# A change to a kernel

A Trainium2 kernel in raw Bass. Each change is traced through the code before it is run; then its result is given, and at the end why.

## The inputs

From the reference program:

~~~python
D_MODEL = 1024
BATCH = 1
SEQ = 1024
DEPTH = 1
D_MIX = D_MODEL
D_LRU = D_MIX // 2
LRU_BLOCKS = 8
LRU_BLOCK = D_LRU // LRU_BLOCKS
LRU_C = 8.0
CONV_W = 4
CONV_LEFT = 2
N_ATT_HEADS = 4
D_ATT = D_MIX - D_LRU
HEAD_DV = D_ATT // N_ATT_HEADS
HEAD_DK = HEAD_DV // 2
QK_W = N_ATT_HEADS * 2 * HEAD_DK
D_IN_PROJ = 2 * D_LRU + 2 * QK_W + D_ATT
SPLITS = [D_LRU, 2 * D_LRU, 2 * D_LRU + QK_W, 2 * D_LRU + 2 * QK_W]
N_BUCKETS = 32
MAX_DISTANCE = 128
Q_BLOCK = 128
N_EXPERTS = 16
EC_FACTOR = 2
D_FF_EXPERT = D_MODEL
EPS = 1e-6
D_PLE = 256
D_MIX_2 = 2 * D_MODEL
D_SSM = D_MIX_2 // 2
D_CONF = D_MIX_2 - D_SSM
SSM_HEAD_DIM = 64
SSM_HEADS = D_SSM // SSM_HEAD_DIM
SSM_GROUPS = 2
SSM_HPG = SSM_HEADS // SSM_GROUPS
SSM_STATE = 128
SSM_CONV_K = 4
CHUNK = 128
CONF_K = 31
LN_EPS = 1e-5
RMS_EPS = 1e-5
COLS = (D_SSM,
        D_SSM,
        SSM_GROUPS * SSM_STATE,
        SSM_GROUPS * SSM_STATE,
        SSM_HEADS,
        2 * D_CONF,
        D_CONF)
def setup_inputs(seed=0):
    out = dict(first_inputs(seed))
    for name, value in second_inputs(seed + 1).items():
        if name != "x":
            out[name + "_2"] = value
    return out
def setup_inputs(seed=0):
    import zlib
    import numpy as np
    out = dict(_drawn_inputs(seed))
    spreads = {}
    factors = {'lru_b_a': 2.707,
     'g_q': 8.0,
     'g_k': 8.0,
     'lambda_qk': 4.237,
     'g_attn_out': 6.791,
     'rel_bias': 4.001,
     'g_norm2': 3.363}
    for name, (base, spread) in spreads.items():
        noise = np.random.default_rng([zlib.crc32(name.encode()), seed]).standard_normal(out[name].shape)
        drawn = base * np.exp(spread * noise) if base else spread * noise
        out[name] = jnp.asarray(drawn.astype(out[name].dtype))
    for name, factor in factors.items():
        out[name] = (out[name] * factor).astype(out[name].dtype)
    return out
~~~

## The kernel

This version passes the check below. Parts that the changes do not touch are left out, as marked.

~~~python
import math
import numpy as np
import concourse.bass as bass
from concourse import mybir
from contextlib import ExitStack
F32 = mybir.dt.float32
F32R = mybir.dt.float32r
U32 = mybir.dt.uint32
ALU = mybir.AluOpType
ACT = mybir.ActivationFunctionType
AX = mybir.AxisListType
P = 128
D = 1024
S = 1024
KD = D // P
NT = S // P
HALF = 512
EPS = 1e-6
NLRU = 4
HEADS = 4
DK = 64
# ... lines 22 to 33 left out
NU = 3
# ... lines 35 to 40 left out
def program(nc, A, one_hot, out):
# ... lines 42 to 50 left out
    def cols(w, c0, n=HALF):
# ... lines 52 to 56 left out
    U_IN = len(units)
# ... lines 58 to 85 left out
    with ctx:
# ... lines 87 to 89 left out
        def sem(name, kept=False):
            s = nc.alloc_semaphore(name=name)
            if not kept:
                first_block_sems.append(s)
            return s
# ... lines 95 to 100 left out
        def rounded(name, first, shape):
            return nc.alloc_sbuf_tensor_at(name, shape, F32R, offset=ARENA + first * 4096)
        ident = sb("ident", [P, P])
# ... lines 104 to 110 left out
        Q = ctx.enter_context(nc.psum_tensor("Q", [P, 8, HALF], F32))
        def tiles(first, count=1, width=1024):
            a = arena[:, first * 1024:first * 1024 + count * width]
            return a.rearrange("p (k n) -> p k n", k=count) if count > 1 else a
        def bank2(pair):
            return Q[:, 2 * pair:2 * pair + 2, :].rearrange("p a b -> p (a b)")
        at = [0]
# ... lines 118 to 142 left out
        eps_col = small_cols(1)
# ... lines 144 to 146 left out
        VROWS = 42
# ... lines 148 to 168 left out
        def g_link(ins):
            counts["g"] += 1
            ins.then_inc(g_done, 1)
            nc.gpsimd.wait_ge(g_done, counts["g"])
# ... lines 173 to 295 left out
        def feature_parts(f):
            s, c0 = (U_IN + f // 4) % NU, P * (f % 4)
# ... lines 298 to 323 left out
        with nc.Block() as block:
            @block.sync
            def _(sync):
# ... lines 327 to 334 left out
                for d in range(2):
                    for g, name in enumerate(("lru_w_a", "lru_w_x")):
                        for half in range(2):
                            src = A[name][0, d].rearrange("(b two) c n -> two c b n", two=2)[half]
                            sync.dma_start(gate_w[DK * half:DK * half + DK, 2 * d + g], src).then_inc(gate_in, 16)
                send_units(sync, U_GATE1 + NU)
            @block.gpsimd
            def _(pool):
# ... lines 343 to 347 left out
                nc.gpsimd.memset(eps_col, EPS).then_inc(consts, 1)
# ... lines 349 to 355 left out
            def _(pe):
# ... lines 357 to 376 left out
                def feature(f):
# ... lines 378 to 381 left out
                    for half in range(2):
                        at = slice(HALF * half, HALF * half + HALF)
# ... lines 384 to 400 left out
                def early(f, k):
# ... lines 402 to 404 left out
                    for half in range(2):
                        at = slice(HALF * half, HALF * half + HALF)
                        ins = three(Q[:, 2 * f + half, :], high[:, k], low[:, k],
                                    h1_high[:, k, at], h1_low[:, k, at], k == 0, k == KD - 1)
# ... lines 409 to 412 left out
                nc.tensor.transpose(Q[:, 7, 0:4 * KD], row_stack, ident[0:4 * KD, 0:4 * KD]).then_inc(row_tr, 1)
# ... lines 414 to 447 left out
                for t in range(NT):
                    n = 32 + t
                    pair_free(pe, n)
                    for k in range(KD):
# ... lines 452 to 454 left out
                        at = slice(P * t, P * t + P)
                        ins = three(Q[:, 2 * (n % 4), :], h1_high[:, k, at], h1_low[:, k, at],
# ... lines 457 to 459 left out
            def _(dve):
# ... lines 461 to 464 left out
                def add_rows(half):
                    at = slice(KD // 2 * half, KD // 2 * half + KD // 2)
                    made, rows, raw = (a.rearrange("p (s k) -> p s k", s=2)[:, :, at]
# ... lines 468 to 470 left out
                    v_link(nc.vector.tensor_tensor(made, raw, rows, ALU.add))
                    v_link(nc.vector.scalar_tensor_tensor(made[:, 1], made[:, 1], 1.0, row_cols[:, 2 * KD:][:, at],
                                                          ALU.add, ALU.mult))
                def scaled(k):
                    nc.vector.tensor_scalar(h_whole[:, k], hT[:, k], mod_cols[:, KD + k:KD + k + 1],
                                            mod_cols[:, k:k + 1], ALU.mult, ALU.add).then_inc(h_scaled, 1)
                def h_rest(k):
                    dve.wait_ge(h1_high_ready, k + 1)
                    nc.vector.tensor_tensor(h1_low[:, k], h_whole[:, k], h1_high[:, k].bitcast(F32), ALU.subtract)\
                        .then_inc(h1_low_ready, 1)
                def in_rest(f):
                    dve.wait_ge(in_high_ready, f + 1)
                    src, high, low = feature_parts(f) if f < FEATURES else v_parts(f - FEATURES)
                    nc.vector.tensor_tensor(low, src, high.bitcast(F32), ALU.subtract).then_inc(in_low_ready, 1)
                def copy_x(m):
                    dve.wait_ge(proj_mm, m + 1)
                    nc.vector.tensor_copy(x_lru[:, m, LEFT:LEFT + S], bank2(m)).then_inc(proj_v, 1)
                def conv(m):
                    dve.wait_ge(proj_v, m + 1)
                    for j in range(TAPS):
                        w = conv_w[:, NLRU * j + m:NLRU * j + m + 1]
                        if j == 0:
                            ins = nc.vector.tensor_scalar(xc[:, m], x_lru[:, m, 0:S], w, conv_b[:, m:m + 1],
                                                          ALU.mult, ALU.add)
                        else:
                            ins = nc.vector.scalar_tensor_tensor(xc[:, m], x_lru[:, m, j:j + S], w, xc[:, m],
                                                                 ALU.mult, ALU.add)
# ... lines 498 to 500 left out
                def recurrence(j):
                    m, d = divmod(j, 2)
                    dve.wait_ge(gates_ready, j + 1)
                    dve.wait_ge(xc_ready, m + 1)
                    nc.vector.scalar_tensor_tensor(t_r, t_r, 1.0, t_t, ALU.add, ALU.mult).then_inc(ratio_ready, 1)
# ... lines 506 to 508 left out
                    if d == 0:
                        v_link(nc.vector.tensor_tensor_scan(y_fwd, t_a, t_i, 0.0, ALU.mult, ALU.add))
                    else:
                        v_link(nc.vector.tensor_tensor_scan(t_t[:, ::-1], t_a[:, ::-1], t_i[:, ::-1], 0.0,
                                                            ALU.mult, ALU.add))
                        v_link(nc.vector.tensor_tensor(t_t, y_fwd, t_t, ALU.add))
# ... lines 515 to 521 left out
                for t in range(NT):
                    dve.wait_ge(rstd_ready, t + 1)
                    v_link(nc.vector.reciprocal(rstd[:, t:t + 1], rstd[:, t:t + 1]))
# ... lines 525 to 557 left out
                v_link(nc.vector.tensor_tensor(m_, m_, p_, ALU.add))
# ... lines 559 to 562 left out
                v_link(nc.vector.memset(x_lru[:, :, LEFT + S:], 0.0))
# ... lines 564 to 584 left out
            def _(act):
                def h_first(k):
                    act.wait_ge(h_scaled, k + 1)
                    nc.scalar.activation(h1_high[:, k], h_whole[:, k], ACT.Copy).then_inc(h1_high_ready, 1)
                def in_first(f):
# ... lines 590 to 598 left out
                    nc.scalar.activation(high, src, ACT.Copy).then_inc(in_high_ready, 1)
                def evacuate(f):
# ... lines 601 to 604 left out
                    else:
                        nc.scalar.activation(qk[:, f - 8], bank2(n % 4), ACT.Copy).then_inc(proj_s, 1)
                def gates(j):
                    m, d = divmod(j, 2)
                    if j:
                        act.wait_ge(v_done, lru_level[j - 1])
                    for g, dst in enumerate((t_r, t_i)):
# ... lines 612 to 614 left out
                        nc.scalar.activation(dst, bank2(n % 4), ACT.Sigmoid, bias=lru_b[:, b0:b0 + 1])\
                            .then_inc(proj_s, 1)
                    act.wait_ge(proj_s, 3 * j + 3)
                    c0 = NLRU * d + m
                    nc.scalar.activation(t_a, t_r, ACT.Exp, scale=c8[:, c0:c0 + 1])
                    nc.scalar.activation(t_t, t_r, ACT.Tanh, scale=c8n[:, c0:c0 + 1])
                    nc.scalar.activation(t_r, t_r, ACT.Exp, scale=c16[:, c0:c0 + 1]).then_inc(gates_ready, 1)
# ... lines 622 to 626 left out
                def read_turn(t):
                    act.wait_ge(tr_mm, t + 1)
                    nc.scalar.activation(hT[:, :, P * t:P * t + P],
                                         bank2(t % 2).rearrange("p (k n) -> p k n", k=KD), ACT.Copy)\
                        .then_inc(tr_odd, 1)
                act.wait_ge(consts, 2)
                for t in range(NT):
                    if t % 2 == 0:
                        act.wait_ge(x_in[t // 2], 16)
                    nc.scalar.activation(tiles(24), x_sb[:, t], ACT.Square, accum_out=ssq[:, t:t + 1])\
                        .then_inc(ssq_ready, 1)
                    act.wait_ge(ssq_ready, t + 1)
                    nc.scalar.activation(rstd[:, t:t + 1], ssq[:, t:t + 1], ACT.Sqrt, bias=eps_col, scale=1.0 / D)\
# ... lines 640 to 655 left out
                nc.scalar.activation(e_, e_, ACT.Exp, scale=-1.0).then_inc(lam_exp, 1)
                for f in (5, 6):
                    in_first(f)
                for j in range(STEPS):
# ... lines 660 to 663 left out
                    nc.scalar.activation(t_r, t_r, ACT.Sqrt).then_inc(root_ready, 1)
# ... lines 665 to 673 left out
        bias_near = [tiles(14 + h // 2)[:, HALF * (h % 2):HALF * (h % 2) + HALF] for h in range(HEADS)]
        bias_all = arena[:, 16 * 1024:16 * 1024 + HEADS * BIAS_W].rearrange("p (h n) -> p h n", h=HEADS)
        hot_in, table_ready = sem("hot_in"), sem("table_ready")
        near_mm, near_ready = sem("near_mm"), sem("near_ready")
        bias_sent, bias_in = sem("bias_sent"), sem("bias_in")
# ... lines 679 to 693 stand in the diff
        ylru_high_ready, ylru_low_ready = sem("ylru_high_ready", kept=True), sem("ylru_low_ready", kept=True)
        def y_rest(dve, m):
# ... lines 696 to 702 stand in the diff
        part_ready = sem("part_ready", kept=True)
        row_mm = sem("row_mm", kept=True)
        mod_added = sem("mod_added")
        scale_made = sem("scale_made", kept=True)
        def mod_half(u):
            return mod_rows[u - u % 2][:, HALF * (u % 2):HALF * (u % 2) + HALF]
        with nc.Block() as block:
# ... lines 710 to 716 left out
            def _(pool):
                def choose(a, base, pattern, per_row):
                    ins = nc.gpsimd.affine_select(out=a, in_=a, compare_op=ALU.is_equal, fill=0.0, base=base,
                                                  pattern=pattern, channel_multiplier=per_row)
                    ins.then_inc(masks, 1)
                    made.append(1)
# ... lines 723 to 735 stand in the diff
                pool.wait_ge(bias_sent, 16 * HEADS)
                for h in range(HEADS):
                    skewed = bias_rows[h, P:].rearrange("(p n) -> p n", n=HALF - 1)[:, 0:NEAR]
                    pool.dma_start(bias_all[:, h, 6 * P:6 * P + NEAR], skewed).then_inc(bias_in, 16)
                pool.wait_ge(bias_in, 16 * HEADS)
            @block.tensor
            def _(pe):
# ... lines 743 to 749 left out
                def next_vector(i):
                    row_product(i)
                    if i < 5:
                        mod_product(pe, unit(pe, U_GATE1 + i + 1), 5)
                def sums(g):
# ... lines 755 to 781 stand in the diff
                    for h in range(HEADS):
                        nc.tensor.matmul(Q[:, h, :], table_bc[:, h], hot, start=True, stop=True).then_inc(near_mm, 1)
                mod_product(pe, unit(pe, U_GATE1), 5)
                pe.wait_ge(lam_ready, 1)
# ... lines 786 to 800 stand in the diff
                    act.wait_ge(mod_mm, 5 + i)
                    if i:
                        act.wait_ge(row_mm, i)
                    nc.scalar.activation(part_sb, Q[:, 5, :], ACT.Copy).then_inc(part_ready, 1)
                def square(n):
                    if n >= 2:
                        act.wait_ge(sum_mm, n - 1)
# ... lines 808 to 829 stand in the diff
                    nc.scalar.activation(y_high[m][:], y_lru[:, m], ACT.Copy).then_inc(ylru_high_ready, 1)
# ... lines 831 to 841 stand in the diff
                high_rows(1)
                part(5)
            @block.vector
            def _(dve):
                def added(i):
                    m = mod_half(4 + i)
                    dve.wait_ge(row_mm, i + 1)
                    nc.vector.tensor_tensor(m, Q[:, 4, :], m, ALU.add).then_inc(mod_added, 1)
                for h in range(HEADS):
                    ins = nc.vector.tensor_scalar_mul(table_bc[:, h], table_h[0:NB, h:h + 1].broadcast_to((NB, P)), -1.0)
                ins.then_inc(table_ready, 1)
                nc.vector.tensor_tensor(lam_pr[0:DK, 0:2], lam_in[0:DK].rearrange("p (a b) -> p a b", b=2)[:, :, 0],
                                        lam_in[0:DK].rearrange("p (a b) -> p a b", b=2)[:, :, 1],
                                        ALU.mult).then_inc(lam_ready, 1)
                nc.vector.tensor_scalar_mul(qk_gain[:, 0:1], qk_gain[:, 0:1], -DK ** -0.5)
# ... lines 857 to 867 stand in the diff
                                                   bank2(3 * (n % 2)), ALU.mult, ALU.mult).then_inc(qk_normed, 1)
                dve.wait_ge(lam_e, 1)
                v_link(nc.vector.tensor_tensor(lam[:, 0:1], lam_pr[:, 2:3], lam_pr[:, 3:4], ALU.subtract))
                v_link(nc.vector.tensor_scalar_add(lam[:, 0:1], lam[:, 0:1], LAM_INIT))
                v_link(nc.vector.tensor_scalar_mul(lam[:, 1:2], lam[:, 0:1], -1.0))
                for h in range(HEADS):
                    dve.wait_ge(near_mm, h + 1)
# ... lines 875 to 901 stand in the diff
        wT = [tiles(0).rearrange("p (k n) -> p k n", k=NT), tiles(1).rearrange("p (k n) -> p k n", k=NT)]
        score_mm = sem("score_mm")
        max_ready = sem("max_ready")
        exp_ready = sem("exp_ready")
        w_row = sem("w_row")
# ... lines 907 to 912 left out
        W1_EARLY = rounded("out_high1", 10, [P, KD // 2, HALF])
# ... lines 914 to 918 left out
        def out_first(act, n, k):
            act.wait_ge(w_ready[(U_OUT + n) % NU], unit_level(U_OUT + n))
            src, high, _ = out_parts(n, k)
            nc.scalar.activation(high, src, ACT.Copy).then_inc(out_high_ready, 1)
        def out_rest(dve, n, k):
            dve.wait_ge(out_high_ready, KD * n + k + 1)
            src, high, low = out_parts(n, k)
            nc.vector.tensor_tensor(low, src, high.bitcast(F32), ALU.subtract).then_inc(out_low_ready, 1)
        SPLIT_AT = 20
        nc.clear_and_free_semaphores(early_sems)
        with nc.Block() as block:
            @block.tensor
            def _(pe):
                def scores(i):
                    h, t = divmod(i, NT)
                    for j in range(2):
                        if i:
                            pe.wait_ge(max_ready, 2 * (i - 1) + j + 1)
                        rows = slice(DK * j, DK * j + DK)
# ... lines 938 to 942 left out
                def values(i):
                    h, t = divmod(i, NT)
# ... lines 945 to 951 left out
                def turn_weights(i):
# ... lines 953 to 955 left out
                    for k in range(NT):
                        ins = nc.tensor.transpose(Q[:, 4 + k // 4, P * (k % 4):P * (k % 4) + P],
                                                  score[i % 3][0][:, P * k:P * k + P], ident[:])
# ... lines 959 to 968 left out
            def _(dve):
                def maxima(i):
                    h, t = divmod(i, NT)
                    bias = bias_all[:, h, P * (NT - 1 - t):P * (NT - 1 - t) + S]
                    for j in range(2):
# ... lines 974 to 977 left out
                        nc.vector.tensor_tensor_reduce(out=score[i % 3][j], in0=bank2(j), in1=bias, scale=1.0,
                                                       scalar=3.0e38, op0=ALU.add, op1=ALU.min,
                                                       accum_out=nmx[:, c:c + 1]).then_inc(max_ready, 1)
                def weights(i):
# ... lines 982 to 985 left out
                    v_link(nc.vector.reciprocal(rl[:, r:r + 2], lsum[:, c:c + 2]))
# ... lines 987 to 989 left out
                    nc.vector.scalar_tensor_tensor(p0, p1, share, p0, ALU.mult, ALU.add).then_inc(w_row, 1)
# ... lines 991 to 999 left out
            def _(act):
                def evacuate(i):
# ... lines 1002 to 1004 left out
                    nc.scalar.activation(wT[i % 2], bank2(2).rearrange("p (k n) -> p k n", k=NT), ACT.Copy)\
                        .then_inc(wT_ready, 1)
                def output(i):
                    h, t = divmod(i, NT)
                    act.wait_ge(pv_mm, i + 1)
                    over_sum = rl[:, 2 * (i % 4):2 * (i % 4) + 1]
                    nc.scalar.activation(o_rows[:, h, t], Q[:, 6 + i % 2, 0:P], ACT.Copy, scale=over_sum)
                    if i:
                        act.wait_ge(o_ready, i)
                    nc.scalar.activation(o_square, Q[:, 6 + i % 2, 0:P], ACT.Square, scale=over_sum,
                                         accum_out=o_ssq[:, i:i + 1]).then_inc(o_ready, 1)
                for i in range(TURNS):
                    for j in range(2):
# ... lines 1018 to 1021 left out
                        nc.scalar.activation(score[i % 3][j], score[i % 3][j], ACT.Exp, bias=nmx[:, c:c + 1], scale=-1.0,
                                             accum_out=lsum[:, c:c + 1]).then_inc(exp_ready, 1)
# ... lines 1024 to 1036 left out
        att_high, att_low = rounded("att_high", 28, [P, HEADS, S]), rounded("att_low", 24, [P, HEADS, S])
# ... lines 1038 to 1074 left out
        def ple(pe, i):
            t, n = divmod(i, 2)
# ... lines 1077 to 1082 left out
        def keep_ple(act, i):
            t, n = divmod(i, 2)
            act.wait_ge(ple_mm, i + 1)
            nc.scalar.activation(ple_stage[i], Q[:, PLE_BANKS[i % 4], :], ACT.Copy).then_inc(ple_kept, 1)
# ... lines 1087 to 1089 left out
        with nc.Block() as block:
# ... lines 1091 to 1114 left out
            def _(pe):
                def three(n, t, k):
                    bank, at = Q[:, (NT * n + t) % 4, :], slice(P * t, P * t + P)
                    _, w_high, w_low = out_parts(n, k)
                    high, low = (y_high[k][:], y_low[:, k]) if k < NLRU else (att_high[:, k - NLRU], att_low[:, k - NLRU])
                    nc.tensor.matmul(bank, high[:, at], w_high, start=k == 0, stop=False)
                    nc.tensor.matmul(bank, high[:, at], w_low, start=False, stop=False)
                    return nc.tensor.matmul(bank, low[:, at], w_high, start=False, stop=k == KD - 1)
# ... lines 1123 to 1131 left out
                def turn_heads(h):
# ... lines 1133 to 1135 left out
                    for t in range(NT):
                        ins = nc.tensor.transpose(Q[:, 4 + 2 * (h % 2) + t // 4, P * (t % 4):P * (t % 4) + P],
                                                  o_rows[:, h, t], ident[:])
                    ins.then_inc(att_tr, 1)
                def turn(t):
# ... lines 1141 to 1145 left out
                    for k in range(KD):
                        ins = nc.tensor.transpose(Q[:, 4 + k // 4, P * (k % 4):P * (k % 4) + P],
                                                  h2[t % 4][:, P * k:P * k + P], ident[:])
# ... lines 1149 to 1206 left out
                nc.tensor.transpose(Q[:, 6, E:2 * E], best_f, ident[0:E, 0:E]).then_inc(top_tr, 1)
            @block.scalar
            def _(act):
                nc.scalar.activation(o_inv, o_ssq, ACT.Sqrt, bias=eps_col, scale=1.0 / P).then_inc(osq_ready, 1)
                for m in range(2, NLRU):
                    nc.scalar.activation(y_high[m][:], y_lru[:, m], ACT.Copy).then_inc(ylru_high_ready, 1)
# ... lines 1213 to 1234 left out
                nc.scalar.activation(pT[:, 0], bank2(1), ACT.Copy).then_inc(pT_ready, 1)
# ... lines 1236 to 1242 left out
                for i in range(2):
# ... lines 1244 to 1246 left out
                    nc.scalar.activation(late_part, Q[:, 0, :], ACT.Copy).then_inc(part_ready, 1)
# ... lines 1248 to 1260 left out
            def _(dve):
# ... lines 1262 to 1299 left out
                nc.vector.scalar_tensor_tensor(SCALE2, SCALE2, 1.0, gain2, ALU.add, ALU.mult).then_inc(scale_made, 1)
# ... lines 1301 to 1303 left out
                for t in range(NT):
# ... lines 1305 to 1312 left out
                    nc.vector.tensor_tensor(h2[t % 4], h2[t % 4], SHIFT2, ALU.add).then_inc(h2_ready, 1)
# ... lines 1314 to 1318 left out
                nc.vector.tensor_tensor(aff, raw, top.broadcast_to((P, 2, HT, E)), ALU.subtract).then_inc(shifted, 1)
# ... lines 1320 to 1338 left out
                nc.vector.tensor_tensor(best_f, best_f, late_f, ALU.add).then_inc(top_ready, 1)
# ... lines 1340 to 1455 left out
        FOLD = S // GROUPS
# ... lines 1457 to 1462 left out
        def split_of2(i):
            if chunks[i][0] == "dt":
                return dt_w[:], w2_high[i % 2][:, :, 0:SH], w2_high[i % 2][:, :, SH:2 * SH]
            u, c0 = chunk_of(chunks[i])
# ... lines 1467 to 1510 left out
        def product2(pe, n, i, k, halves):
            if chunks[i][0] == "dt":
                high, low, rows = w2_high[i % 2][:, :, 0:SH], w2_high[i % 2][:, :, SH:2 * SH], slice(0, SH)
            else:
                u, c0 = chunk_of(chunks[i])
# ... lines 1516 to 1523 left out
        def high_part2(act, i):
# ... lines 1525 to 1530 left out
            nc.scalar.activation(high, src, ACT.Copy).then_inc(split_high, 1)
        def low_part2(dve, i):
            src, high, low = split_of2(i)
            dve.wait_ge(split_high, i + 1)
            nc.vector.tensor_tensor(low, src, high.bitcast(F32), ALU.subtract).then_inc(split_low, 1)
        with nc.Block() as block:
# ... lines 1537 to 1559 left out
            def _(pe):
# ... lines 1561 to 1636 left out
                for m in range(12):
                    bank, c0 = 5 + 2 * (m // 6), VROWS * (m % 6)
# ... lines 1639 to 1642 left out
            def _(act):
# ... lines 1644 to 1649 left out
                def high(r, j):
# ... lines 1651 to 1654 left out
                    nc.scalar.activation(split_of(r, j)[0][:], chunk_src(r, j), ACT.Copy).then_inc(high_ready, 1)
# ... lines 1656 to 1708 left out
            def _(dve):
                def low_part(t):
                    dve.wait_ge(emb_T, t + 1)
                    cols_t = slice(P * t, P * t + P)
                    nc.vector.tensor_tensor(hT_low[:, :, cols_t], bank2(t % 2).rearrange("p (k n) -> p k n", k=KD),
                                            hT_high[:, :, cols_t].bitcast(F32), ALU.subtract).then_inc(emb_T_low, 1)
# ... lines 1715 to 1722 left out
                def low(r, j):
                    wh, wl = split_of(r, j)
                    dve.wait_ge(high_ready, nth(r, j) + 1)
                    nc.vector.tensor_tensor(wl[:], chunk_src(r, j), wh[:].bitcast(F32), ALU.subtract).then_inc(low_v, 1)
# ... lines 1727 to 1790 left out
                for t in range(NT):
# ... lines 1792 to 1798 left out
                    nc.vector.scalar_tensor_tensor(xt[t], xt[t], rstd[:, t:t + 1], emb_b,
                                                   ALU.mult, ALU.add).then_inc(emb_ready, 1)
# ... lines 1801 to 1809 left out
            def _(pool):
# ... lines 1811 to 1816 left out
                def scatter(e):
# ... lines 1818 to 1820 left out
                    nc.gpsimd.indirect_dma_start(
                        out=tokens_acc, out_offset=bass.IndirectOffsetOnAxis(ap=idx[:, e:e + 1], axis=0),
                        in_=y_e, in_offset=None, compute_op=ALU.add).then_inc(y_added, 16)
# ... lines 1824 to 1849 left out
        with nc.Block() as block:
# ... lines 1851 to 1870 left out
            def _(pe):
                def spread(n):
                    for g in range(GROUPS):
                        c0 = FOLD * (g % 2)
                        ins = nc.tensor.matmul(Q[:, 2 * pair_of(n) + g // 2, c0:c0 + FOLD],
                                               ident[:, 32 * g:32 * g + 1].broadcast_to((P, P)), folded,
                                               start=True, stop=True)
                    return ins
                for n, (kind, m) in enumerate(order):
# ... lines 1880 to 1900 left out
                    if kind == "mean":
                        pe.wait_ge(in2_s, s_level["mean", 0])
                        spread(n).then_inc(in2_mm, 1)
# ... lines 1904 to 1908 left out
                    for k in range(KD):
                        if (kind, m) == ("z", 6) and k == SPREAD_AT:
                            pe.wait_ge(rs_ready, 1)
                            spread(place["var", 1]).then_inc(in2_mm, 1)
# ... lines 1913 to 1915 left out
            def _(act):
# ... lines 1917 to 1920 left out
                def squares():
                    for k in range(KD):
                        act.wait_ge(centred, k + 1)
                        nc.scalar.activation(conf_sq[k], conf[:, k], ACT.Square).then_inc(sq_ready2, 1)
                def conf_silu(k):
                    act.wait_ge(conf_scaled, k + 1)
                    nc.scalar.activation(conf[:, k], conf[:, k], ACT.Silu, bias=vecs[:, k, 38:39],
                                         scale=vecs[:, k, 37:38]).then_inc(conf_act, 1)
                nc.scalar.activation(dt_cols[:, 1:2], dt_cols[:, 1:2], ACT.Exp).then_inc(rate_ready, 1)
                for todo, what in act_list:
                    if todo == "high":
                        if what >= AHEAD:
                            high_part2(act, what)
                        if what == DT_AT + 3:
                            act.wait_ge(dt_folded, 16 * NT)
                            s_link(nc.scalar.activation(dt_e, dt_f, ACT.Abs))
                            nc.scalar.activation(dt_e, dt_e, ACT.Exp, scale=-1.0).then_inc(dt_exp, 1)
                        if what == DT_AT + 4:
                            act.wait_ge(seg_shift, 1)
                            nc.scalar.activation(dt_q, dt_q, ACT.Exp, scale=-1.0).then_inc(seg_e, 1)
# ... lines 1941 to 1972 left out
                    elif kind in ("mean", "var") and m == 0:
                        func, bias, scale = (ACT.Copy, 0.0, 1.0) if kind == "mean" else (ACT.Sqrt, eps5_col, 1.0 / D)
# ... lines 1975 to 1989 left out
            def _(dve):
# ... lines 1991 to 2002 left out
                def gated_value(what):
# ... lines 2004 to 2006 left out
                    nc.vector.scalar_tensor_tensor(u_sb[:, m % U_HELD], bank2(pair_of(n)), vecs[:, m, 40:41],
                                                   sig, ALU.add, ALU.mult).then_inc(in2_v, 1)
# ... lines 2009 to 2072 left out
                for k in range(KD):
                    nc.vector.scalar_tensor_tensor(conf[:, k], bank2(pair_of(n)), -1.0 / D, conf[:, k],
                                                   ALU.mult, ALU.add).then_inc(centred, 1)
# ... lines 2076 to 2080 left out
                nc.vector.reciprocal(folded, folded).then_inc(rs_ready, 1)
# ... lines 2082 to 2090 left out
        with nc.Block() as block:
# ... lines 2092 to 2167 left out
            def _(act):
                nc.scalar.activation(grown, keep[:, P:2 * P], ACT.Exp).then_inc(grown_ready, 1)
                for i in range(STEPS):
# ... lines 2171 to 2184 left out
                    nc.scalar.activation(decayed[i % 3], decayed[i % 3], ACT.Exp, scale=-1.0).then_inc(decay_ready, 1)
                    if g == 0:
# ... lines 2187 to 2189 left out
                        nc.scalar.activation(turned[c % 2], Q[:, 2, 0:256], ACT.Copy).then_inc(turned_ready, 1)
# ... lines 2191 to 2195 left out
            def _(dve):
# ... lines 2197 to 2230 left out
                def carried(i):
                    dve.wait_ge(from_mm, i - 1)
                    per_head = grown[:, HPG * i:HPG * i + HPG].rearrange("p (h o) -> p h o", o=1)
                    nc.vector.tensor_tensor(from_state[i % 2].rearrange("p (h n) -> p h n", h=HPG),
                                            Q[:, FROM_BANK, :].rearrange("p (h n) -> p h n", h=HPG),
                                            per_head.broadcast_to((P, HPG, DK)), ALU.mult).then_inc(from_ready, 1)
                def update(i):
                    c, g = divmod(i, 2)
                    if c < NT - 1:
# ... lines 2240 to 2244 left out
                        nc.vector.tensor_tensor(sg, sg, Q[:, STATE_BANKS[i % 2], :], ALU.add).then_inc(state_ready, 1)
# ... lines 2246 to 2305 left out
        def root_2(act, t):
            act.wait_ge(var2, t + 1)
            nc.scalar.activation(rstd[:, t:t + 1], mv[:, 1:2], ACT.Sqrt, bias=eps5_col).then_inc(root2_, 1)
        with nc.Block() as block:
            @block.sync
            def _(sync):
# ... lines 2312 to 2318 left out
                rows_of = h_emb.rearrange("(t p) d -> p t d", p=P)
                sync.wait_ge(ysum_ready, 2)
                for t in (0, 4):
                    sync.dma_start(res[:, t:t + 3], rows_of[:, t:t + 3]).then_inc(res_in[0], 16)
                sync.wait_ge(ysum_mm, 1)
                for t in (3, 7):
                    sync.dma_start(res[:, t], rows_of[:, t]).then_inc(res_in[1], 16)
# ... lines 2326 to 2341 left out
            def _(pool):
                for s in range(1, 6):
                    slot = home_of(U_OUT2 + s)
                    for k in range(KD):
                        src, low, high = ring[slot][:, k], ring_low[:, slot, k], unit_high[s % 2][:, k].bitcast(F32)
                        pool.wait_ge(unit_high_ready, KD * s + k + 1)
                        nc.gpsimd.tensor_tensor(low, src, high, ALU.subtract).then_inc(unit_low_ready, 1)
# ... lines 2349 to 2405 left out
            def _(act):
                def unit_high_part(s):
# ... lines 2408 to 2412 left out
                    if s in (2, 3):
                        for k in range(KD):
                            ins = nc.scalar.activation(ring[slot][:, k], ring[slot][:, k], ACT.Copy,
                                                       scale=vecs[:, k, 39:40])
# ... lines 2417 to 2430 left out
                for b in range(KD):
                    act.wait_ge(gated_y, b + 1)
                    nc.scalar.activation(z_sb[:, b], y_ssm[:, b], ACT.Square).then_inc(ysq_ready, 1)
# ... lines 2434 to 2441 left out
                for t in range(NT):
                    act.wait_ge(var1, t + 1)
                    nc.scalar.activation(rstd[:, t:t + 1], mv[:, 1:2], ACT.Sqrt, bias=eps5_col).then_inc(root1, 1)
# ... lines 2445 to 2459 left out
            def _(dve):
# ... lines 2461 to 2470 left out
                def first_low(k):
                    dve.wait_ge(unit_high_ready, k + 1)
                    slot = home_of(U_OUT2)
                    nc.vector.tensor_tensor(ring_low[:, slot, k], ring[slot][:, k], unit_high[0][:, k].bitcast(F32),
                                            ALU.subtract).then_inc(first_low_ready, 1)
# ... lines 2476 to 2489 left out
                def y_low_part(t):
                    dve.wait_ge(y_high_ready, t + 1)
                    nc.vector.tensor_tensor(y_low[:, :, tile_cols(t)], y_ssm[:, :, tile_cols(t)],
                                            y_high[:, :, tile_cols(t)].bitcast(F32), ALU.subtract).then_inc(y_low_ready, 1)
# ... lines 2494 to 2517 left out
                for s in range(2):
# ... lines 2519 to 2530 left out
                    if s == 0:
                        dve.wait_ge(yroot_ready, 1)
                        nc.vector.reciprocal(y_rs, y_rs).then_inc(y_scaled, 1)
                y_low_part(NT - 1)
                dve.wait_ge(y_scaled, 1)
                for i, (s, t) in enumerate(y_order):
                    half = slice(HALF * (s - 2), HALF * (s - 2) + HALF)
                    for g in range(2):
# ... lines 2539 to 2541 left out
                        nc.vector.scalar_tensor_tensor(res[:, t, half], Q[:, 4 + j % 4, :],
                                                       y_rs[:, NT * g + t:NT * g + t + 1], res[:, t, half],
                                                       ALU.mult, ALU.add).then_inc(res_part, 1)
# ... lines 2545 to 2554 left out
                for i, (n, t) in enumerate(g_order):
# ... lines 2556 to 2565 left out
                    if n == 1:
# ... lines 2567 to 2574 left out
                        nc.vector.scalar_tensor_tensor(res[:, t], res[:, t], rstd[:, t:t + 1], ln2_b,
                                                       ALU.mult, ALU.add).then_inc(out_ready, 1)
# ... lines 2577 to 2598 left out
~~~

## The check

Each version is built for the chip and then run in the instruction-level simulator with its race detector on. The run must end, and the outputs must be finite and agree with the reference within bounds. A version can fail by a data race, a semaphore race, a deadlock, NaN or inf, wrong values, a read of memory that it has not written, or a refusal by the build. The simulator fills memory that was never written with NaN and refuses most reads of bytes that still belong to an earlier tile. The race detector takes semaphore waits and drains, with what follows from them, as order. Queue order serves between TensorE's matmuls and transposes, except in the row-tile case below; on another engine it does not order a compute instruction's write after an earlier compute instruction's read, whatever the distance. It also counts as data races, when nothing orders them, two engines on one PSUM bank and 32-partition quadrant, reads included; two matmuls from different row tiles of one tiling mode into one bank and quadrant; and two Pool instructions in which different Q7 cores both read or both write the same 16 partitions, the cores being counted from each operand's start partition. A wait on an engine's compute instruction covers its earlier compute instructions. Most reads of SBUF or PSUM bytes last written under another tensor's name are refused, padding included.

## Change 1, to the kernel above

~~~diff
--- before.py
+++ after.py
@@ -679,15 +679,17 @@
         lam_ready, lam_mm, lam_e = sem("lam_ready"), sem("lam_mm"), sem("lam_e")
         sq_ready, sum_mm, root_q, qk_normed = sem("sq_ready"), sem("sum_mm"), sem("root_q"), sem("qk_normed")
         VECS = 2 * HEADS
-        qk_sum = tiles(5)[:, 0:HEADS * VECS].rearrange("p (b r) -> p b r", b=HEADS)
-        spread_whole = tiles(4)[:, 0:HALF]
+        QUARTER, REPEAT = S // 4, P // VECS
+        qk_sum = tiles(4)[:, 0:HALF].rearrange("p (b r) -> p b r", b=HEADS)
+        lower = tiles(5)[:, 0:1]
+        sign = tiles(5)[:, 1:2]
         qk_spread = rounded("qk_spread", 4, [P, 2, HEADS, P])[:, 1]
-        qk_parts = rounded("qk_parts", 3, [P, S])
+        qk_parts = rounded("qk_parts", 3, [P, 4, QUARTER])
+        qk_high = rounded("qk_high", 2, [P, 4, QUARTER])
+        qk_lower = tiles(3)[:, HALF:].rearrange("p (g n) -> p g n", g=2)
+        mask_tr, lower_ready, sign_ready, qk_lower_ready = (sem(n) for n in ("mask_tr", "lower_ready", "sign_ready",
+                                                                            "qk_lower_ready"))
         sum_bank = (6, 2)
-        def rows_of(g):
-            return slice(DK * g, DK * g + VECS)
-        def rest_of(g):
-            return slice(DK * g + 32, DK * g + 32 + VECS)
         parts_high, parts_low, mask_ready = sem("parts_high"), sem("parts_low"), sem("mask_ready")
         y_high = [rounded(f"ylru_high{m}", t, [P, S]) for m, t in enumerate((6, 7, 8, 9))]
         y_low = rounded("ylru_low", 34, [P, NLRU, S])
@@ -696,7 +698,7 @@
             dve.wait_ge(ylru_high_ready, m + 1)
             nc.vector.tensor_tensor(y_low[:, m], y_lru[:, m], y_high[m][:].bitcast(F32), ALU.subtract)\
                 .then_inc(ylru_low_ready, 1)
-        qk_rows = tiles(2)
+        qk_rows = tiles(2)[:, 0:HALF].rearrange("p (g n) -> p g n", g=2)
         masks, rows_inv, spread_mm = sem("masks"), sem("rows_inv"), sem("spread_mm")
         part_sb = tiles(5)[:, HALF:]
         gain2_in = sem("gain2_in", kept=True)
@@ -723,13 +725,9 @@
                     pool.wait_ge(masks, len(made))
                 made = []
                 g_link(nc.gpsimd.memset(qk_sum, 1.0))
-                g_link(nc.gpsimd.memset(spread_whole, 1.0))
-                choose(qk_sum[0:DK], 0, [[-2, HEADS], [1, VECS]], 0)
-                choose(qk_sum[DK:P], -1, [[-2, HEADS], [1, VECS]], 0)
-                for g in range(4):
-                    choose(spread_whole[32 * g:32 * g + 32].rearrange("r (b two p) -> r b two p", b=HEADS, two=2), 0,
-                           [[-2, HEADS], [-1, 2], [0, DK]], 1)
-                nc.gpsimd.memset(qk_parts[:].bitcast(F32), 0.0).then_inc(masks, 1)
+                for j in range(2):
+                    choose(qk_sum[DK * j:DK * j + DK].rearrange("p b (o v) -> p b o v", v=VECS), -j,
+                           [[-2, HEADS], [0, REPEAT], [1, VECS]], 0)
                 for h in range(HEADS):
                     pool.wait_ge(near_ready, h + 1)
                     pool.dma_start(bias_rows[h].rearrange("(p n) -> p n", p=P), bias_near[h]).then_inc(bias_sent, 16)
@@ -755,27 +753,31 @@
                     for b in range(HEADS):
                         n = HEADS * g + b
                         pe.wait_ge(sq_ready, n + 1)
-                        for half in range(2):
-                            ins = nc.tensor.matmul(Q[rows_of(g), sum_bank[g] + half, :], qk_sum[:, b],
-                                                   tiles(n % 2)[:, HALF * half:HALF * half + HALF],
+                        for q in range(4):
+                            ins = nc.tensor.matmul(Q[32 * q:32 * q + 32, sum_bank[g], 0:QUARTER], qk_sum[:, b, 0:32],
+                                                   tiles(n % 2)[:, QUARTER * q:QUARTER * q + QUARTER],
                                                    start=b == 0, stop=b == HEADS - 1)
                         ins.then_inc(sum_mm, 1)
                         if b % 2:
                             next_vector(2 * g + b // 2)
+                        if g and b:
+                            spread(b - 1)
                         if n == 1:
                             near()
-                def spread(g):
+                    if g:
+                        spread(HEADS - 1)
+                def spread(n):
+                    g, b = divmod(n, HEADS)
+                    pe.wait_ge(mask_ready, 1)
                     pe.wait_ge(parts_low, g + 1)
-                    span = slice(DK * g, DK * g + 32 + VECS)
-                    for b in range(HEADS):
-                        n = HEADS * g + b
-                        if n >= 2:
-                            pe.wait_ge(qk_normed, n - 1)
-                        for half in range(2):
-                            ins = nc.tensor.matmul(Q[:, 6 * (n % 2) + half, :], qk_spread[span, b],
-                                                   qk_parts[span, HALF * half:HALF * half + HALF],
-                                                   start=True, stop=True)
-                        ins.then_inc(spread_mm, 1)
+                    if n >= 2:
+                        pe.wait_ge(qk_normed, n - 1)
+                    for q in range(4):
+                        c0 = QUARTER * (q % 2)
+                        ins = nc.tensor.matmul(Q[:, 6 * (n % 2) + q // 2, c0:c0 + QUARTER],
+                                               qk_spread[32 * q:32 * q + 32, b], qk_parts[32 * q:32 * q + 32, g],
+                                               start=True, stop=True)
+                    ins.then_inc(spread_mm, 1)
                 def near():
                     pe.wait_ge(hot_in, 16)
                     pe.wait_ge(table_ready, 1)
@@ -786,15 +788,18 @@
                 nc.tensor.matmul(Q[:, 4, 0:2], ones[0:DK, :], lam_pr[0:DK, 0:2], start=True, stop=True)\
                     .then_inc(lam_mm, 1)
                 pe.wait_ge(masks, 2)
+                for b in range(HEADS):
+                    ins = nc.tensor.transpose(Q[:, 7, P * b:P * b + P], qk_sum[:, b], ident[:])
+                ins.then_inc(mask_tr, 1)
                 sums(0)
                 pe.wait_ge(near_ready, HEADS)
                 sums(1)
                 next_vector(4)
-                pe.wait_ge(masks, 7)
-                pe.wait_ge(mask_ready, 1)
-                spread(0)
+                spread(HEADS)
+                spread(HEADS + 1)
                 row_product(5)
-                spread(1)
+                spread(HEADS + 2)
+                spread(HEADS + 3)
             @block.scalar
             def _(act):
                 def part(i):
@@ -808,22 +813,24 @@
                     nc.scalar.activation(tiles(n % 2), qk[:, n], ACT.Square).then_inc(sq_ready, 1)
                 def root(g):
                     act.wait_ge(sum_mm, HEADS * (g + 1))
-                    nc.scalar.activation(qk_rows[rows_of(g)],
-                                         Q[rows_of(g), sum_bank[g]:sum_bank[g] + 2, :].rearrange("p a b -> p (a b)"),
-                                         ACT.Sqrt, bias=eps_col[rows_of(g)], scale=1.0 / DK).then_inc(root_q, 1)
+                    nc.scalar.activation(qk_rows[:, g], Q[:, sum_bank[g], 0:QUARTER], ACT.Sqrt,
+                                         bias=eps_col, scale=1.0 / DK).then_inc(root_q, 1)
                 def high_rows(g):
                     act.wait_ge(rows_inv, g + 1)
-                    nc.scalar.activation(qk_parts[rows_of(g)], qk_rows[rows_of(g)], ACT.Copy).then_inc(parts_high, 1)
+                    nc.scalar.activation(qk_high[:, 2 + g], qk_rows[:, g], ACT.Copy).then_inc(parts_high, 1)
                 square(0)
                 square(1)
+                nc.scalar.activation(tiles(5)[:, DK:P].rearrange("p (o e) -> p o e", e=VECS),
+                                     ident[:].rearrange("p (o two e) -> p o two e", two=2, e=VECS)[:, :, 1],
+                                     ACT.Square, accum_out=lower).then_inc(lower_ready, 1)
                 act.wait_ge(lam_mm, 1)
                 nc.scalar.activation(lam_pr[:, 2:4], Q[:, 4, 0:2], ACT.Exp).then_inc(lam_e, 1)
                 part(0)
                 square(2)
                 square(3)
-                act.wait_ge(masks, 6)
-                nc.scalar.activation(qk_spread, spread_whole.rearrange("r (b p) -> r b p", b=HEADS), ACT.Copy)\
-                    .then_inc(mask_ready, 1)
+                act.wait_ge(mask_tr, 1)
+                nc.scalar.activation(qk_spread, Q[:, 7, :].rearrange("r (b p) -> r b p", b=HEADS), ACT.Copy,
+                                     scale=2.0 * VECS / 32).then_inc(mask_ready, 1)
                 part(1)
                 act.wait_ge(near_mm, HEADS)
                 for m in range(2):
@@ -831,11 +838,10 @@
                 root(0)
                 square(4)
                 square(5)
+                high_rows(0)
                 part(2)
                 square(6)
                 square(7)
-                act.wait_ge(masks, 7)
-                high_rows(0)
                 part(3)
                 root(1)
                 part(4)
@@ -857,11 +863,14 @@
                 v_link(nc.vector.tensor_scalar_mul(go_col, go_col, 1.0 - LAM_INIT))
                 def invert(g):
                     dve.wait_ge(root_q, g + 1)
-                    nc.vector.reciprocal(qk_rows[rows_of(g)], qk_rows[rows_of(g)]).then_inc(rows_inv, 1)
+                    nc.vector.reciprocal(qk_rows[:, g], qk_rows[:, g]).then_inc(rows_inv, 1)
+                    dve.wait_ge(rows_inv, g + 1)
+                    nc.vector.tensor_scalar_mul(qk_lower[:, g], qk_rows[:, g], lower).then_inc(qk_lower_ready, 1)
                 def low_rows(g):
                     dve.wait_ge(parts_high, g + 1)
-                    nc.vector.tensor_tensor(qk_parts[rest_of(g)], qk_rows[rows_of(g)],
-                                            qk_parts[rows_of(g)].bitcast(F32), ALU.subtract).then_inc(parts_low, 1)
+                    dve.wait_ge(qk_lower_ready, g + 1)
+                    nc.vector.scalar_tensor_tensor(qk_parts[:, g], qk_high[:, 2 + g].bitcast(F32), sign, qk_lower[:, g],
+                                                   ALU.mult, ALU.add).then_inc(parts_low, 1)
                 def norm(n):
                     dve.wait_ge(spread_mm, n + 1)
                     nc.vector.scalar_tensor_tensor(qk[:, n], qk[:, n], qk_gain[:, n // HEADS:n // HEADS + 1],
@@ -875,27 +884,34 @@
                     nc.vector.tensor_copy(bias_near[h], Q[:, h, :]).then_inc(near_ready, 1)
                 dve.wait_ge(mod_in, 4 * 16)
                 added(0)
+                dve.wait_ge(lower_ready, 1)
+                nc.vector.tensor_scalar(sign, lower, -2.0, 1.0, ALU.mult, ALU.add).then_inc(sign_ready, 1)
                 for m in range(2):
                     y_rest(dve, m)
                 added(1)
                 invert(0)
+                dve.wait_ge(sign_ready, 1)
+                low_rows(0)
                 added(2)
-                low_rows(0)
                 dve.wait_ge(near_ready, HEADS)
-                for h in range(HEADS):
+                def far(h):
                     nc.vector.tensor_copy(bias_all[:, h, 0:6 * P], bias_near[h][:, 0:1].broadcast_to((P, 6 * P)))
                     nc.vector.tensor_copy(bias_all[:, h, 6 * P + NEAR:],
                                           bias_near[h][:, HALF - 1:HALF].broadcast_to((P, 6 * P)))
+                far(0)
+                for n in range(HEADS - 1):
+                    norm(n)
+                    far(n + 1)
                 added(3)
+                norm(HEADS - 1)
                 invert(1)
+                low_rows(1)
                 added(4)
-                norm(0)
-                low_rows(1)
-                for n in range(1, HEADS):
-                    norm(n)
+                norm(HEADS)
+                norm(HEADS + 1)
                 added(5)
-                for n in range(HEADS, 2 * HEADS):
-                    norm(n)
+                norm(HEADS + 2)
+                norm(HEADS + 3)
         TURNS = HEADS * NT
         early_sems = list(first_block_sems)
         score = [[tiles(14), tiles(15)], [tiles(4), tiles(5)], [tiles(2), tiles(3)]]
~~~

### Trace

1. The hunks, in order.
- Hunk 1: QUARTER = 256, REPEAT = 16. `qk_sum` becomes tile 4 columns 0:512, shape [128, 4, 128]. `lower` and `sign` are tile 5 columns 0 and 1. `qk_parts` is [P, 4, 256] on tile 3, `qk_high` the same on tile 2, `qk_lower` tile 3 columns 512:1024. Four new semaphores.
- Hunk 2: `qk_rows` shrinks to tile 2 columns 0:512, as [P, 2, 256].
- Hunk 3: Pool makes two `choose` calls; `spread_whole` and the `qk_parts` memset go.
- Hunk 4: `sums` writes four 32-partition outputs in `sum_bank[g]`; `spread(n)` issues four matmuls with 32-row operands; spread(0..3) move into `sums(1)`.
- Hunk 5: four transposes into bank 7, `mask_tr`; the `masks` 7 wait goes; spread(4..7) around `row_product(5)`.
- Hunk 6: ScalarE `root`, `high_rows`, the `lower` activation, `qk_spread` copied from bank 7.
- Hunk 7: `high_rows(0)` moves ahead of `part(2)`.
- Hunk 8: VectorE `invert` and `low_rows` rewritten.
- Hunk 9: `sign`, and a new order of `far`, `norm`, `added`.

2. Do the `masks` counts still meet? Each `choose` does `ins.then_inc(masks, 1)`, so the total is 2. The waits for 6 and 7 are all removed, and `pe.wait_ge(masks, 2)` needs both calls. The count closes.

3. Who writes each name before its first read? `qk_rows[:, g]` (tile 2, columns 256g..256g+255) is written by `root(g)`. `qk_high[:, 2 + g]` is columns 512+256g onward of tile 2, written and read under `qk_high`, behind `parts_high`. `qk_parts[:, g]` is tile 3 columns 0:512; `low_rows` writes all 128 partitions, so the removed memset is not missed. `qk_lower` sits in the other half of tile 3, written in `invert`, read behind `qk_lower_ready`. `qk_spread` is the upper half of tile 4, apart from `qk_sum`. `lower` is read behind `lower_ready`, `sign` behind `sign_ready`. The activation's main output, tile 5 columns 64:128, is [P, 8, 8], matching `ident[...][:, :, 1]`, and clear of `part_sb` at 512. No name reads another's bytes.

4. Are the values right? The mask keeps 1 where v = 2b + j, on partitions 64j..64j+63, repeated every 8 columns. `sums` therefore puts vector r % 8 of token quarter q on partition 32q + r. `lower[p]` is 1 where (p // 8) is odd, and `sign` = 1 − 2·lower. `low_rows` gives high where lower = 0, and rows − high where lower = 1. Each 32-row block holds high, low, high, low, whose sum is twice the value; the scale 2.0 · 8 / 32 = 0.5 cancels it. The arithmetic agrees.

5. Do the four matmuls of `sums` collide? For g = 0, q = 0..3 write `Q[32 * q:32 * q + 32, 6, 0:256]`, both operands starting at partition 0 with 128 rows. These are column tiles of one row position, on separate quadrants. The Trainium skill, "PSUM — Partial Sum Buffer", states that different column tiles may share a bank and that a starting matmul clears bits only on the quadrants it writes. Each `start=b == 0` touches its own quadrant. The Trainium skill, "TensorE: Matmul & The Clock Gate", lists 0, 32, 64 and 96 as tile positions, so q = 3 is a legal operand here and in `spread`. The interleaved spreads start groups in banks 0, 1, 6, 7, never in bank 2 where `sums(1)` accumulates.

6. Bank 7 and bank 6 across engines. The transposes write bank 7; ScalarE reads it after `act.wait_ge(mask_tr, 1)`. `sums(0)` now stays in bank 6. The next write of bank 7 is spread(1), behind `pe.wait_ge(mask_ready, 1)`. spread(1) also writes bank 6, which `root(0)` read; the chain `root_q`, `invert(0)`, `low_rows(0)`, `parts_low` 1 orders it. Banks 0 and 1 are free for spread(0) through `pe.wait_ge(near_ready, HEADS)` ahead of `sums(1)`. spread(2) waits `qk_normed` 1, spread(3) waits 2, spread(7) waits 6: each is the `norm` that read the same pair. These accesses are ordered.

7. Can spread(0) be reached? In `sums(1)`, b = 1, n = 5: `sq_ready` 6 comes from `square(5)`, which waits `sum_mm` 4. `next_vector(2)` follows; the waits in `row_product` are left out. `part(2)` follows `high_rows(0)`, which waits `rows_inv` 1; `invert(0)` follows `added(1)` (`row_mm` 2, made in `sums(0)`) and waits `root_q` 1. `low_rows(0)` now stands before `added(2)`, so `parts_low` 1 needs nothing from `next_vector(2)`. Later: norm(2) needs `spread_mm` 3, issued at b = 3; `added(3)` needs `row_mm` 4, issued just before it. spread(4) needs `parts_low` 2: `root(1)`, then `part(4)` (`mod_mm` 9, `row_mm` 4), `high_rows(1)`. `added(5)` needs `row_mm` 6, issued before spread(6), which waits `qk_normed` 5 from norm(4). The printed waits form no cycle.

8. Do the four matmuls of `spread` collide? For n = 0:
- q = 0: operands on partitions 0:32, output bank 0, columns 0:256.
- q = 1: operands on partitions 32:64, output bank 0, columns 256:512.
- q = 2: partitions 64:96, bank 1, columns 0:256.
- q = 3: partitions 96:128, bank 1, columns 256:512.
The output is `Q[:, 6 * (n % 2) + q // 2, c0:c0 + QUARTER]`, all 128 partitions, so every quadrant of the bank. `qk_spread[32 * q:32 * q + 32, b]` places q = 0 and q = 1 in different row tiles of the same 32-row mode. The loop holds no wait, drain or increment; `ins.then_inc(spread_mm, 1)` comes after q = 3. The Trainium skill, "PSUM — Partial Sum Buffer", states that different row tiles cannot use one bank at the same time and that software must synchronise them; disjoint columns do not help. The check excludes row tiles from queue order and names this pair as a data race. For n = 1 the same pairs land in banks 6 and 7, for n = 7 again. In the earlier code both halves of one n used one `span` and separate banks. The later block's `spread` packs two outputs per bank too, but with full 128-row operands, so it offers no parallel. The race stands at q = 0 against q = 1.

9. Remaining neighbours. `norm(0..3)` writes `qk[:, 0..3]` while `square(4..7)` reads `qk[:, 4..7]`: disjoint. `square(0..3)` finished before `sum_mm` 4, which precedes `spread_mm` 1 through `root(0)`. The in-place reciprocal is followed by `dve.wait_ge(rows_inv, g + 1)` before its read. `far(h)` stays behind `near_ready`. Space use stays inside existing arena tiles.

10. Weighing. Counts, names, values and wait order hold on the printed lines, and no operand breaks a stated rule, so a refusal by the build is the lesser possibility. The row-tile pair in `spread` is unordered on every schedule and is met at spread(0), inside `sums(1)` at b = 1. The version is expected to build and then stop on a PSUM data race in bank 0.

Verdict before the run: it fails with a data race (chance of passing: 5 in 100).

### Result

The version failed with a data race.

~~~text
PsumBankConflict: PSUM bank conflict (core 0): PE WRITE(Q) and the earlier PE WRITE(Q) both use PSUM bank 0, partitions 0-31, and nothing orders them: the earlier instruction is PE instruction #1206 and engine PE is only synchronized with PE instructions through #1188. PSUM collision: two Tensor Engine matmuls from different row tiles (stationary operands at SBUF partitions 0 and 32, tiling mode 32x128) write the same PSUM bank quadrant (partitions 0-127 and 0-127) without ordering. The PE array runs different row tiles of one tiling mode concurrently; on trn2 this is NRT error 1004 (PSUM_COLLISION) at 4 or more fp32 columns per matmul and silently wrong sums at 1-2 columns.
Prior Instruction I-2100 :  PE Matmult wait:S[parts_low]>=1 out=[dt.float32@Q_set:[[4096, 128], [1, 256]]] in=[dt.float32r@qk_parts_1960_set:[[1024, 32], [1, 256]], dt.float32r@qk_spread_1959_set+512:[[1024, 32], [1, 128]]] start_tensor_calc=True stop_tensor_calc=True tile_size=(32, 128) tile_position=(0, 0) 
Current Instruction I-2101 :  PE Matmult out=[dt.float32@Q_set+256:[[4096, 128], [1, 256]]] in=[dt.float32r@qk_parts_1960_set+32768:[[1024, 32], [1, 256]], dt.float32r@qk_spread_1959_set+33280:[[1024, 32], [1, 128]]] start_tensor_calc=True stop_tensor_calc=True tile_size=(32, 128) tile_position=(32, 0) 
~~~

## Trying a fix

Step 8 found this fault. The message's #1206, I-2100, is q = 0 of spread(0) at tile_position (0, 0); I-2101 is q = 1 at (32, 0), 256 columns further in bank 0. PE is synchronized only through #1188. The pair q = 2 and q = 3 repeats it, as does every n, so each later quarter of a bank needs a wait.

~~~diff
--- before.py
+++ after.py
@@ -773,10 +773,13 @@
                     if n >= 2:
                         pe.wait_ge(qk_normed, n - 1)
-                    for q in range(4):
-                        c0 = QUARTER * (q % 2)
-                        ins = nc.tensor.matmul(Q[:, 6 * (n % 2) + q // 2, c0:c0 + QUARTER],
-                                               qk_spread[32 * q:32 * q + 32, b], qk_parts[32 * q:32 * q + 32, g],
-                                               start=True, stop=True)
-                    ins.then_inc(spread_mm, 1)
+                    for side in range(2):
+                        if side:
+                            pe.wait_ge(spread_mm, 2 * n + 1)
+                        c0 = QUARTER * side
+                        for q in (side, side + 2):
+                            ins = nc.tensor.matmul(Q[:, 6 * (n % 2) + q // 2, c0:c0 + QUARTER],
+                                                   qk_spread[32 * q:32 * q + 32, b], qk_parts[32 * q:32 * q + 32, g],
+                                                   start=True, stop=True)
+                        ins.then_inc(spread_mm, 1)
                 def near():
                     pe.wait_ge(hot_in, 16)
@@ -873,5 +876,5 @@
                                                    ALU.mult, ALU.add).then_inc(parts_low, 1)
                 def norm(n):
-                    dve.wait_ge(spread_mm, n + 1)
+                    dve.wait_ge(spread_mm, 2 * n + 2)
                     nc.vector.scalar_tensor_tensor(qk[:, n], qk[:, n], qk_gain[:, n // HEADS:n // HEADS + 1],
                                                    bank2(3 * (n % 2)), ALU.mult, ALU.mult).then_inc(qk_normed, 1)
~~~

q = 0 and q = 2 use separate banks and raise `spread_mm` to 2n + 1; the wait then orders both before q = 1 and q = 3. `norm(n)` waits for 2n + 2, after all four. Reuse of a pair stays behind `qk_normed`. The new wait needs only PE's own earlier work, so it adds no cycle. The risks are a left-out wait on `spread_mm` and a second fault after spread(0), which the first run did not reach; both seem smaller than the chance of a clean run. Chance of passing: 86 in 100.

The patched version passed the check.

The run confirms that the wait inside `spread` removes the reported race and that the doubled `spread_mm` levels meet; the patched version was not run on a chip. The patch cures the fault. It gives up the overlap of q = 0 and q = 2 with q = 1 and q = 3, and the wait also holds q = 1 behind q = 2, which uses another bank. Change 1's layout stays. The printed lines show no other place to mend.

## Why change 1 failed

The rule comes from the Trainium skill, "PSUM — Partial Sum Buffer": different row tiles must not use one bank at once, and software must order them. At 256 columns a chip would be harmed too, with error 1004 (not run on a chip).

In the earlier kernel both halves of one n used one `span` and each had its own bank, and `qk_normed` ordered each reuse of a bank from n = 2 on.

The trace in hindsight. No step had to be corrected for the verdict. Step 8 decided it and holds; step 10 placed the stop at spread(0), as the wait on `parts_low` 1 confirms.

The result settles the build doubt: the operands at partition 96 were accepted. In the failing version the run reached spread(0), so the order of step 7 was tested only that far, and it rested on left-out waits in `row_product` and `unit`; the patched version ran to the end with the same order around `spread`. Step 4's arithmetic was not compared with the reference in the failing run. The patched version keeps the mask, `lower`, `sign` and the scale 0.5, and its outputs agree within bounds, which supports the step in the simulator only. The trace named no second fault, and the patched run showed none.

To carry over. When a change slices matmul operands into row blocks that fall in different row tiles, list the bank and quadrants of each output. Two row tiles of one tiling mode writing one bank and quadrant need a semaphore wait or a drain between them, or separate banks, since disjoint columns and queue order do not protect them.
